# A change to a kernel

A Trainium2 kernel in raw Bass. Each change is traced through the code before it is run; then its result is given, and at the end why.

## The inputs

From the reference program:

~~~python
D_MODEL = 1024
BATCH = 1
SEQ = 256
DEPTH = 2
CHUNK = 64
HEAD_DIM = 64
BLOCK_Q = 128
EPS = 1e-6
A_HEADS = 8
A_KV_HEADS = 2
WINDOW = 128
WINDOW_CHUNKS = WINDOW // CHUNK
B_HEADS = 8
C_HEADS = 8
N_BRANCHES = 3
A_Q = A_HEADS * HEAD_DIM
A_KV = A_KV_HEADS * HEAD_DIM
B_W = B_HEADS * HEAD_DIM
C_W = C_HEADS * HEAD_DIM
IN_SIZES = (A_Q, A_KV, A_KV, B_W, B_W, B_W, B_HEADS, C_W, C_W, C_W, N_BRANCHES * D_MODEL)
IN_COLS = sum(IN_SIZES)
FORGET_OFF = A_Q + 2 * A_KV + 3 * B_W
PEER_HEADS = 8
PEER_NKEYS = 128
PEER_EXPERTS = PEER_NKEYS * PEER_NKEYS
PEER_DKEY = 128
PEER_TOPK = 16
PEER_BLOCK = 128
ADA_PARTS = 6
kernel_name = "chunk_causal_hybrid_gated_mixers_peer"
_drawn_inputs = setup_inputs
def setup_inputs(seed: int = 0) -> dict:
    key = jax.random.key(seed)
    ks = jax.random.split(key, 24)
    f32 = jnp.float32
    D, L = D_MODEL, DEPTH
    def nrm(k, shape, scale):
        return jax.random.normal(k, shape, f32) * scale
    col_scale = jnp.ones((IN_COLS,), f32).at[FORGET_OFF:FORGET_OFF + B_HEADS].set(0.1)
    return {
        'x': nrm(ks[0], (BATCH, SEQ, D), 1.0),
        'c': nrm(ks[1], (BATCH, D), 1.0),
        'w_ada': nrm(ks[2], (L, D, ADA_PARTS * D), 0.5 * D ** -0.5),
        'b_ada': nrm(ks[3], (L, ADA_PARTS * D), 0.02),
        'norm1_g': 1.0 + nrm(ks[4], (L, D), 0.02),
        'w_in': nrm(ks[5], (L, D, IN_COLS), D ** -0.5) * col_scale,
        'b_gate': nrm(ks[6], (L, N_BRANCHES, D), 0.02),
        'q_norm_a': 1.0 + nrm(ks[7], (L, HEAD_DIM), 0.02),
        'k_norm_a': 1.0 + nrm(ks[8], (L, HEAD_DIM), 0.02),
        'sinks': nrm(ks[9], (L, A_HEADS), 0.5),
        'q_norm_b': 1.0 + nrm(ks[10], (L, HEAD_DIM), 0.02),
        'k_norm_b': 1.0 + nrm(ks[11], (L, HEAD_DIM), 0.02),
        'b_forget': 2.0 + 4.0 * jax.random.uniform(ks[12], (L, B_HEADS), f32),
        'w_out_a': nrm(ks[13], (L, A_Q, D), A_Q ** -0.5),
        'w_out_b': nrm(ks[14], (L, B_W, D), B_W ** -0.5),
        'w_out_c': nrm(ks[15], (L, C_W, D), C_W ** -0.5),
        'w_out': nrm(ks[16], (L, D, D), D ** -0.5),
        'norm2_g': 1.0 + nrm(ks[17], (L, D), 0.02),
        'w_query': nrm(ks[18], (L, D, PEER_HEADS * PEER_DKEY), D ** -0.5),
        'q_norm_peer': 1.0 + nrm(ks[19], (L, PEER_DKEY), 0.02),
        'sub_keys_1': nrm(ks[20], (L, PEER_HEADS, PEER_NKEYS, PEER_DKEY // 2), (PEER_DKEY // 2) ** -0.5),
        'sub_keys_2': nrm(ks[21], (L, PEER_HEADS, PEER_NKEYS, PEER_DKEY // 2), (PEER_DKEY // 2) ** -0.5),
        'expert_u': nrm(ks[22], (L, PEER_EXPERTS, D), D ** -0.5),
        'expert_v': nrm(ks[23], (L, PEER_EXPERTS, D), 0.5),
    }
def setup_inputs(seed=0):
    import zlib
    import numpy as np
    out = dict(_drawn_inputs(seed))
    spreads = {}
    factors = {'norm1_g': 5.408,
     'b_gate': 8.0,
     'q_norm_a': 8.0,
     'k_norm_a': 8.0,
     'sinks': 7.264,
     'q_norm_b': 8.0,
     'k_norm_b': 8.0,
     'norm2_g': 3.197,
     'q_norm_peer': 3.22}
    for name, (base, spread) in spreads.items():
        noise = np.random.default_rng([zlib.crc32(name.encode()), seed]).standard_normal(out[name].shape)
        drawn = base * np.exp(spread * noise) if base else spread * noise
        out[name] = jnp.asarray(drawn.astype(out[name].dtype))
    for name, factor in factors.items():
        out[name] = (out[name] * factor).astype(out[name].dtype)
    return out
~~~

## The kernel

This version passes the check below. Parts that the changes do not touch are left out, as marked.

~~~python
import concourse.bass as bass
from concourse import mybir
from contextlib import ExitStack
DEPTH, SEQ, D = 2, 256, 1024
P = 128
KC = D // P
HD = 64
HEADS = 8
EPS = 1e-6
PEER_HEADS, TOPK, NKEYS = 8, 16, 128
NEG = -1e30
N_QKV = 32
N_GATE = 3 * KC
N_BR = 12
N_OUT = KC
N_QUERY = KC
N_PEER = 2 * NKEYS
EARLY = 88
BOTH = NKEYS - EARLY
T_GATE = N_QKV
T_BR = T_GATE + N_GATE
T_OUT = T_BR + N_BR
T_QUERY = T_OUT + N_OUT
T_PEER = T_QUERY + N_QUERY
T_BOTH = T_PEER + EARLY
T_DOWN = T_BOTH + 2 * BOTH
TILES = T_PEER + N_PEER
assert TILES == T_DOWN + EARLY
N_ADA = 6 * KC
ADA_FIRST = 2 * KC
ADA_QKV = 3 * KC
ADA_LATE = 3 * KC
ADA_GROUPS = N_ADA // 2
MG1, MS2, MC2, MG2, MS1, MC1 = (KC * n for n in range(6))
H_MERGED, H_2, H_READY = KC, KC + 1, 2 * KC + 1
HI_MERGED, HI_2, HI_READY = KC, 2 * KC, 3 * KC
M_MIX, M_MERGED, M_2, M_READY = KC, KC + 6, 2 * KC + 6, 3 * KC + 6
RAW = 4
SPLIT = 2
O_GATE = N_QKV
O_BR = O_GATE + N_GATE
O_OUT = O_BR + N_BR
O_QUERY = O_OUT + N_OUT
O_PEER = O_QUERY + N_QUERY
OUTS = O_PEER + NKEYS
QA, KA, VA, QB, KB, VB, FG, QC, KCT, VC = 0, 4, 5, 6, 10, 14, 18, 19, 23, 27
V_TILES = [VA] + [VB + i for i in range(4)] + [VC + i for i in range(4)]
PB_ADA, PG1, PG2, PBG = 0, 48, 56, 64
PQA, PKA, PQB, PKB, PQP, PSINK, PBF = 88, 89, 90, 91, 92, 93, 101
NPAR = 102
C_ID, C_ONE, C_IOTA, C_ZERO, C_EPS = 0, 128, 256, 384, 512
NCONST = 516
X_BLK, X_TRI, X_CM, X_BT = 0, 128, 256, 640
NMIX = 1024
def trunk(nc, stream, par_dram, const_dram, mix_dram, taba_dram, keys_dram, front_dram, ada_dram, x_dram, c_dram,
          out_dram):
    f32, f32r, u32 = mybir.dt.float32, mybir.dt.float32r, mybir.dt.uint32
    ALU, ACT, AX = mybir.AluOpType, mybir.ActivationFunctionType, mybir.AxisListType
    ctx = ExitStack()
    with ctx:
        def sb(name, shape, dt=f32):
            return ctx.enter_context(nc.sbuf_tensor(name, shape, dt))
        def sem(name):
            return ctx.enter_context(nc.semaphore(name))
# ... lines 65 to 82 left out
        idx2T = sb("idx2T", [P, SEQ])
# ... lines 84 to 86 left out
        onehot_b = w_hi.rearrange("p a b -> p (a b)").rearrange("p (r i) -> p r i", r=8)
# ... lines 88 to 91 left out
        iota = const[:, C_IOTA:C_IOTA + P]
# ... lines 93 to 96 left out
        arena = sb("arena", [P, NKEYS, SEQ])
        flat = arena[:, :, :].rearrange("p a b -> p (a b)")
        used = [0]
        def part(n):
            a = flat[:, used[0]:used[0] + n]
            used[0] += n
            return a
# ... lines 104 to 125 left out
        score = part(16 * 256).rearrange("p (u c) -> p u c", u=16)
        rest = part(2 * 128).rearrange("p (r c) -> p r c", r=2)
        cand = part(256)
        candr = part(256)
        sel_v = part(2 * 16).rearrange("p (n k) -> p n k", n=2)
        sel_i = part(16 * 32).rearrange("p (u n k) -> p u n k", u=16, n=2).bitcast(u32)
        top_s = part(16 * 16).rearrange("p (u k) -> p u k", u=16)
        top_p = part(16 * 16).rearrange("p (u k) -> p u k", u=16).bitcast(u32)
# ... lines 134 to 147 left out
        pj = [ctx.enter_context(nc.psum_tensor(f"pj{i}", [P, 512], f32)) for i in range(2)]
        wk = ctx.enter_context(nc.psum_tensor("wk", [P, 6, 512], f32))
        wkf = wk[:, :, :].rearrange("p b c -> p (b c)")
        F_BANK = (2, 4, 3, 5)
        def group_of(n):
            return arena[:, n, :] if isinstance(n, int) else arena[:, bass.ds(n, 1), :].squeeze(1)
# ... lines 154 to 165 left out
        tile_done = sem("tile_done")
        out_free = sem("out_free")
# ... lines 168 to 213 left out
        s_copied = sem("s_copied")
# ... lines 215 to 220 left out
        hot_b = sem("hot_b")
        hot_used = sem("hot_used")
        hot_dist = sem("hot_dist")
# ... lines 224 to 237 left out
        dve_step = sem("dve_step")
        def wait_alone(eng, s, value):
            eng.wait_ge(s, value)
            eng.sem_inc(waits_met, 1)
# ... lines 242 to 280 left out
        def _(act):
            def head(t, j):
                act.wait_ge(raw_loaded[j % RAW], 16 + load_count(t, j))
                act.wait_ge(tile_done, t + 1)
                nc.scalar.activation(hi[j % SPLIT][:, :], raw[j % RAW][:, :], ACT.Copy).then_inc(hi_done, 1)
            def load_count(t, j):
                return (t - (j % RAW)) * (16 // RAW)
            act.wait_ge(setup_loaded, 64)
            nc.scalar.activation(c_tmp[:, :], c_in[:, :], ACT.Exp, scale=-1.0).then_inc(c_exp, 1)
            with act.Fori(0, DEPTH) as l:
# ... lines 291 to 293 left out
                def link(ins):
                    ins.then_inc(act_step, 1)
                    n_link[0] += 1
                    act.wait_ge(act_step, n_link[0])
                def norm(n, sq):
                    act.wait_ge(ss_ready, 2 * l + n + 1)
                    link(nc.scalar.activation(rstd, wk[:, 0, 0:SEQ], ACT.Ln, bias=eps, scale=1.0 / D))
                    nc.scalar.activation(rstd, rstd, ACT.Exp, scale=-0.5).then_inc(rstd_ready, 1)
                    for k in range(KC):
                        shift = (MS1, MS2)[n] + k
                        act.wait_ge(h_ready, l * H_READY + ((0, H_2)[n] + k + 1))
                        nc.scalar.activation(mov_hi[:, k, :], sq[:, k, :], ACT.Identity,
                                             bias=mod[:, shift:shift + 1]).then_inc(h_hi, 1)
# ... lines 307 to 320 left out
                def gate(n):
                    t = L0 + (T_GATE + n)
                    head(t + 2, n + 2)
                    act.wait_ge(tile_done, t + 3)
                    nc.scalar.activation(projT[:, N_QKV + n, :], pj[n % 2][:, 0:SEQ], ACT.Identity,
                                         bias=par[:, PBG + n:PBG + n + 1]).then_inc(out_free, 1)
# ... lines 327 to 360 left out
                def stick_tail(h):
                    act.wait_ge(stick_arg, 8 * l + h + 1)
                    nc.scalar.activation(stick[:, h % 2, 2, :], stick[:, h % 2, 2, :], ACT.Exp)\
                        .then_inc(stick_exp, 1)
# ... lines 365 to 396 left out
                with act.Fori(0, N_OUT // 4) as i:
                    for j in range(4):
                        head(L0 + i * 4 + (T_OUT + 2 + j), j + 2)
                        act.wait_ge(out_free, l * OUTS + i * 4 + (O_OUT + 3 + j))
                        nc.scalar.activation(sq2[:, bass.ds(i * 4 + j, 1), :].squeeze(1),
                                             x[:, bass.ds(i * 4 + j, 1), :].squeeze(1), ACT.Square)\
                            .then_inc(sq_ready, 1)
                norm(1, sq2)
                with act.Fori(0, N_QUERY // 4) as i:
                    for j in range(4):
                        t = L0 + i * 4 + (T_QUERY + j)
                        head(t + 2, j + 2)
                        act.wait_ge(tile_done, t + 3)
                        nc.scalar.activation(queryT[:, bass.ds(i * 4 + j, 1), :].squeeze(1), pj[j % 2][:, 0:SEQ],
                                             ACT.Copy).then_inc(out_free, 1)
                act.wait_ge(out_free, l * OUTS + (O_PEER + 2))
                nc.scalar.activation(sq2, queryT, ACT.Square).then_inc(q_sq, 1)
                act.wait_ge(q_ss, l + 1)
                sqf = sq2.rearrange("p k s -> p (k s)")
                link(nc.scalar.activation(sqf, wkf[:, 0:2048], ACT.Ln, bias=eps, scale=1.0 / P))
                nc.scalar.activation(sqf, sqf, ACT.Exp, scale=-0.5).then_inc(q_rr, 1)
                for u in range(0, 16, 2):
                    act.wait_ge(s_ready, 16 * l + u + 2)
                    nc.scalar.activation(score[:, u:u + 2, :],
                                         wk[:, (u // 2) % 6, :].rearrange("p (u c) -> p u c", u=2), ACT.Copy)\
                        .then_inc(s_copied, 1)
                nc.scalar.preload_act_table(ACT.Gelu_apprx_tanh)
                with act.Fori(0, EARLY // 4) as i:
                    for j in range(4):
                        t = L0 + i * 4 + (T_PEER + j)
                        head(t + 2, j + 2)
                        act.wait_ge(tile_done, t + 3)
                        nc.scalar.activation(arena[:, bass.ds(i * 4 + j, 1), :].squeeze(1), pj[j % 2][:, 0:SEQ],
                                             ACT.Gelu_apprx_tanh).then_inc(out_free, 1)
                act.wait_ge(g_arg, l + 1)
                nc.scalar.activation(top_s, top_s, ACT.Exp).then_inc(g_exp, 1)
                nc.scalar.preload_act_table(ACT.Gelu_apprx_tanh)
                act.wait_ge(route_in, 6 * l + 6)
                def one_hot(pair):
                    act.wait_ge(hot_used, l * SEQ + pair * 8 + 4)
                    for r in range(4):
                        e = nc.scalar.activation(onehot_b[:, r, :], iota, ACT.Abs,
                                                 bias=idx2T[:, bass.ds(pair * 8 + r, 1)], scale=-1.0)
                    e.then_inc(hot_dist, 1)
                    act.wait_ge(hot_dist, l * (SEQ // 8) + pair + 1)
                    nc.scalar.activation(onehot_b[:, 0:4, :], onehot_b[:, 0:4, :].bitcast(f32),
                                         ACT.Relu, bias=1.0, scale=-1.0).then_inc(hot_b, 1)
                def copy_g(group, j):
                    act.wait_ge(g_times, l * (SEQ // 4) + group + 1)
                    nc.scalar.activation(
                        arena[:, EARLY:NKEYS, bass.ds(group * 4, 4)].rearrange("p i t -> p t i"),
                        wk[:, 2 + j, :].rearrange("p (t i) -> p t i", t=4)[:, :, EARLY:NKEYS],
                        ACT.Copy).then_inc(g_free, 1)
                one_hot(l * 0)
                with act.Fori(0, SEQ // 16 - 1) as i:
                    for q in range(4):
                        copy_g(i * 4 + q, q)
                        if q % 2 == 0:
                            one_hot(i * 2 + (q // 2 + 1))
                for q in range(4):
                    copy_g(l * 0 + (SEQ // 4 - 4 + q), q)
                    if q == 0:
                        one_hot(l * 0 + (SEQ // 8 - 1))
                def w_heads(n, s):
                    nc.scalar.activation(w_hi[:, s, :], group_of(n), ACT.Copy).then_inc(w_head, 1)
                act.wait_ge(g_free, l * (SEQ // 4) + (SEQ // 4 + 4))
                for n in range(3):
                    w_heads(n, n)
                with act.Fori(0, BOTH // 4) as i:
                    for j in range(4):
                        t = L0 + i * 8 + (T_BOTH + 2 * j)
                        head(t + 2, 2 * j + 2)
                        act.wait_ge(tile_done, t + 3)
                        nc.scalar.activation(act_g[:, j % 2, :], pj[j % 2][:, 0:SEQ], ACT.Gelu_apprx_tanh)\
                            .then_inc(out_free, 1)
                        w_heads(i * 4 + (j + 3), (j + 3) % 4)
                        head(t + 3, 2 * j + 3)
                act.wait_ge(w_made, (l + 1) * BOTH)
                with act.Fori(0, EARLY // 4 - 1) as i:
                    for j in range(4):
                        t = L0 + i * 4 + (T_DOWN + j)
                        head(t + 2, j + 2)
                        act.wait_ge(tile_done, t + 3)
                        w_heads(i * 4 + (BOTH + j + 3), (j + 3) % 4)
                t = L0 + TILES - 4
                head(t + 2, 2)
                act.wait_ge(tile_done, t + 3)
                w_heads(NKEYS - 1, 3)
                head(t + 3, 3)
                act.wait_ge(tile_done, L0 + TILES + 2)
                for e in range(2):
                    nc.scalar.activation(ftok[:, 1, e * 512:(e + 1) * 512], wk[:, 4 + e, :], ACT.Copy)\
                        .then_inc(f_tok2, 1)
        @block.vector
        def _(dve):
            setup = [0]
            def slink(ins):
                ins.then_inc(setup_step, 1)
                setup[0] += 1
                dve.wait_ge(setup_step, setup[0])
            def rest_of(t, j):
                dve.wait_ge(hi_done, t + 1)
                nc.vector.tensor_tensor(lo[j % SPLIT][:, :], raw[j % RAW][:, :], hi[j % SPLIT][:, :].bitcast(f32),
                                        ALU.subtract).then_inc(lo_done, 1)
# ... lines 501 to 507 left out
            def own_columns(own, src, cols, count):
                n = cols.shape[-1]
                nc.vector.tensor_tensor(own.rearrange("p (a b) -> p a b", a=n), src.rearrange("p (a b) -> p a b", a=n),
                                        ident.unsqueeze(1).to_broadcast([P, n, P]), ALU.mult).then_inc(mod_own, 1)
                dve.wait_ge(mod_own, count)
                nc.vector.tensor_reduce(cols, own.rearrange("p (a b) -> p a b", a=n), AX.X, ALU.add)\
                    .then_inc(mod_read, 1)
# ... lines 515 to 517 left out
            with dve.Fori(0, DEPTH) as l:
# ... lines 519 to 521 left out
                def link(ins):
                    ins.then_inc(dve_step, 1)
                    n_link[0] += 1
                    dve.wait_ge(dve_step, n_link[0])
                def norm(n, sq):
                    def scaled(k):
                        nc.vector.scalar_tensor_tensor(sq[:, k, :], x[:, k, :], amp[:, n, k:k + 1], rstd, ALU.mult,
                                                       ALU.mult).then_inc(h_ready, 1)
# ... lines 530 to 540 left out
                def modulation(used, count, group, cols):
                    dve.wait_ge(used, count)
                    own_columns(wk[:, 1, 256:512], wk[:, 1, 0:256], cols, l * ADA_GROUPS + group + 5)
# ... lines 544 to 559 left out
                def gate(n):
                    rest_of(L0 + (T_GATE + 2 + n), n + 2)
# ... lines 562 to 634 left out
                def stick_tail(h):
                    s = h % 2
                    dve.wait_ge(tail_ready, 8 * l + h + 1)
                    nc.vector.tensor_tensor(stick[:, s, 2, :], stick[:, s, 2, :], wk[:, s, 0:384],
                                            ALU.subtract).then_inc(stick_arg, 1)
                    dve.wait_ge(stick_exp, 8 * l + h + 1)
                    if h >= 2:
                        dve.wait_ge(pv_done, 24 * l + 16 + h - 1)
                    nc.vector.tensor_tensor(stick[:, s, 3, :], stick[:, s, 2, :], cmask,
                                            ALU.mult).then_inc(stick_ready, 1)
# ... lines 645 to 674 left out
                with dve.Fori(0, 3) as br:
                    dve.wait_ge(sigmoids, 3 * l + br + 1)
                    for j in range(4):
# ... lines 678 to 686 left out
                        nc.vector.tensor_tensor(merged[:, 2 * j:2 * j + 2, :], merged[:, 2 * j:2 * j + 2, :],
                                                gated[:, j % 2, :].rearrange("p (o s) -> p o s", o=2),
                                                ALU.add).then_inc(br_add, 1)
                        dve.wait_ge(br_add, n + 1)
                dve.sem_inc(h_ready, 1)
# ... lines 692 to 697 left out
                with dve.Fori(0, N_OUT // 4) as i:
                    for j in range(4):
                        t = L0 + i * 4 + (T_OUT + j)
                        rest_of(t + 2, j + 2)
                        dve.wait_ge(tile_done, t + 3)
                        xk = x[:, bass.ds(i * 4 + j, 1), :].squeeze(1)
                        nc.vector.scalar_tensor_tensor(xk, pj[j % 2][:, 0:SEQ], mod[:, bass.ds(i * 4 + (MG1 + j), 1)],
                                                       xk, ALU.mult, ALU.add).then_inc(out_free, 1)
                norm(1, sq2)
                with dve.Fori(0, N_QUERY // 4) as i:
# ... lines 708 to 712 left out
                early = [0]
                def split_early(n):
                    for _ in range(min(n, EARLY - early[0])):
                        j = early[0]
                        rest_of(L0 + (T_PEER + 2 + j), j + 2)
                        early[0] += 1
                for u in range(16):
                    if u % 2 == 0:
                        wait_alone(dve, s_copied, 8 * l + u // 2 + 1)
                    for n in range(2):
                        s = score[:, u, n * 128:(n + 1) * 128]
                        r = rest[:, n, 0:128]
                        link(nc.vector.max(sel_v[:, n, 0:8], s))
                        nc.vector.max_index(sel_i[:, u, n, 0:8], sel_v[:, n, 0:8], s)
                        link(nc.vector.match_replace(r, sel_v[:, n, 0:8], s, -3e38))
                        link(nc.vector.max(sel_v[:, n, 8:16], r))
                        nc.vector.max_index(sel_i[:, u, n, 8:16], sel_v[:, n, 8:16], r)
                        split_early(2 if n else 1)
                    c = cand
                    link(nc.vector.tensor_tensor(c.rearrange("p (a b) -> p a b", a=16),
                                                 sel_v[:, 0, :].unsqueeze(2).to_broadcast([P, 16, 16]),
                                                 sel_v[:, 1, :].unsqueeze(1).to_broadcast([P, 16, 16]), ALU.add))
                    link(nc.vector.max(top_s[:, u, 0:8], c))
                    nc.vector.max_index(top_p[:, u, 0:8], top_s[:, u, 0:8], c)
                    link(nc.vector.match_replace(candr, top_s[:, u, 0:8], c, -3e38))
                    link(nc.vector.max(top_s[:, u, 8:16], candr))
                    link(nc.vector.max_index(top_p[:, u, 8:16], top_s[:, u, 8:16], candr))
                    split_early(2 if u % 4 == 0 else 1)
                gs, gr = gsum[:, 0, :], gsum[:, 1, :]
                link(nc.vector.tensor_copy(gs, top_s[:, :, 0:1].squeeze(2)))
                nc.vector.tensor_tensor(top_s, top_s, gs.unsqueeze(2).to_broadcast([P, 16, 16]),
# ... lines 744 to 750 left out
                for n in range(2):
                    for b in range(2):
                        hot = pick.rearrange("p (c j) -> p c j", j=16)
                        pf = pos_f[:, n, b * 128:(b + 1) * 128]
                        split_early(5)
                        link(nc.vector.tensor_tensor(hot, pf.unsqueeze(2).to_broadcast([P, 128, 16]),
                                                     iota[:, 0:16].unsqueeze(1).to_broadcast([P, 128, 16]),
                                                     ALU.is_equal))
                        hot4 = pick.rearrange("p (u k j) -> p u k j", u=8, k=16)
                        link(nc.vector.tensor_tensor(
                            hot4, hot4, sel_if[:, b * 8:b * 8 + 8, n, :].unsqueeze(2).to_broadcast([P, 8, 16, 16]),
                            ALU.mult))
                        link(nc.vector.tensor_reduce(idx_tok[:, n, b * 128:(b + 1) * 128], hot, AX.X, ALU.add))
                split_early(EARLY)
                dve.wait_ge(g_exp, l + 1)
                link(nc.vector.tensor_reduce(gs, top_s, AX.X, ALU.add))
                link(nc.vector.reciprocal(gr, gs))
                nc.vector.tensor_tensor(top_s, top_s, gr.unsqueeze(2).to_broadcast([P, 16, 16]),
                                        ALU.mult).then_inc(route_ready, 1)
                for n, dst in enumerate((idx1T, idx2T, gateT)):
                    for b in range(2):
                        dve.wait_ge(route_tr, 6 * l + 2 * n + b + 1)
                        nc.vector.tensor_copy(dst[:, b * P:(b + 1) * P], wk[:, 2 * n + b, 0:P]).then_inc(route_in, 1)
                wait_alone(dve, route_in, 6 * l + 6)
                def one_hot(group, j):
                    dve.wait_ge(hot_used, l * SEQ + group * 4 + 4)
                    if j:
                        nc.vector.tensor_tensor(
                            onehot_b[:, 4:8, :], iota.unsqueeze(1).to_broadcast([P, 4, NKEYS]),
                            idx2T[:, bass.ds(group * 4, 4)].unsqueeze(2).to_broadcast([P, 4, NKEYS]),
                            ALU.is_equal)
                    for r in range(4):
                        nc.vector.tensor_scalar(onehot_a[:, 4 * j + r, :], iota, idx1T[:, bass.ds(group * 4 + r, 1)],
                                                gateT[:, bass.ds(group * 4 + r, 1)], ALU.is_equal,
                                                ALU.mult).then_inc(hot_a, 1)
                def times_g(group, j):
                    dve.wait_ge(hot_used, l * SEQ + group * 4 + 12)
                    a = arena[:, 0:EARLY, bass.ds(group * 4, 4)].rearrange("p i t -> p t i")
                    nc.vector.tensor_tensor(a, wk[:, 2 + j, :].rearrange("p (t i) -> p t i", t=4)[:, :, 0:EARLY], a,
                                            ALU.mult).then_inc(g_times, 1)
                dve.wait_ge(out_free, l * OUTS + (O_PEER + EARLY + 2))
                one_hot(l * 0, 0)
                with dve.Fori(0, ADA_LATE // 2) as i:
                    for q in range(4):
                        one_hot(i * 4 + (q + 1), (q + 1) % 2)
                        times_g(i * 4 + q, q)
                    modulation(late_used, l * (2 * ADA_LATE) + i * 4 + 6, i + ADA_QKV // 2,
                               mod[:, bass.ds(i * 2 + MG2, 2)])
                with dve.Fori(ADA_LATE // 2, SEQ // 16 - 1) as i:
                    for q in range(4):
                        one_hot(i * 4 + (q + 1), (q + 1) % 2)
                        times_g(i * 4 + q, q)
                for q in range(4):
                    if q < 3:
                        one_hot(l * 0 + (SEQ // 4 - 3 + q), (q + 1) % 2)
                    times_g(l * 0 + (SEQ // 4 - 4 + q), q)
                dve.wait_ge(mod_read, (l + 1) * ADA_GROUPS + 4)
                nc.vector.tensor_tensor(mod[:, MG2:MS1], mod[:, MG2:MS1], par[:, MG2:MS1], ALU.add)
                def w_rests(n, s, done):
                    dve.wait_ge(w_head, l * NKEYS + done)
                    nc.vector.tensor_tensor(w_lo[:, s, :], group_of(n), w_hi[:, s, :].bitcast(f32),
                                            ALU.subtract).then_inc(w_rest, 1)
# ... lines 813 to 815 left out
                with dve.Fori(0, BOTH // 4) as i:
                    for j in range(4):
                        t = L0 + i * 8 + (T_BOTH + 2 * j)
                        rest_of(t + 2, 2 * j + 2)
                        dve.wait_ge(out_free, l * OUTS + i * 4 + (O_PEER + EARLY + j + 3))
                        g = group_of(i * 4 + (EARLY + j))
                        nc.vector.tensor_tensor(g, act_g[:, j % 2, :], g, ALU.mult).then_inc(w_made, 1)
# ... lines 823 to 846 left out
        def _(pe):
            def product(out, w_h, w_l, m_h, m_l, first, last):
                pe.matmul(out, w_h, m_h, start=first, stop=False)
                pe.matmul(out, w_h, m_l, start=False, stop=False)
                return pe.matmul(out, w_l, m_h, start=False, stop=last)
            def chunk(j, k):
                return hi[j % SPLIT][:, k * P:(k + 1) * P], lo[j % SPLIT][:, k * P:(k + 1) * P]
# ... lines 854 to 859 left out
            def columns(out, tile, first_chunk, chunks):
                for k in range(chunks):
                    c = first_chunk + k
                    last = pe.matmul(out, c_tmp[:, c:c + 1].to_broadcast([P, P]), tile[:, k * 256:(k + 1) * 256],
                                     start=c == 0, stop=c == KC - 1)
                return last
# ... lines 866 to 873 left out
            with pe.Fori(0, DEPTH) as l:
                L0 = l * TILES
                def squares(n, sq, k):
                    pe.wait_ge(sq_ready, 2 * KC * l + (n * KC + k + 1))
                    last = pe.matmul(wk[:, 0, 0:SEQ], ones, sq[:, k, :], start=k == 0, stop=k == KC - 1)
                    if k == KC - 1:
                        last.then_inc(ss_ready, 1)
                def project(t, j, o, bank, chunks=None):
                    pe.wait_ge(lo_done, t + 1)
                    pe.wait_ge(out_free, l * OUTS + o + 1)
                    for k in range(KC):
                        if chunks is not None:
                            pe.wait_ge(mov_ready, l * M_READY + (chunks + k + 1))
                        last = product(pj[bank][:, 0:SEQ], *chunk(j, k), mov_hi[:, k, :], mov_lo[:, k, :],
                                       k == 0, k == KC - 1)
                    return last
# ... lines 890 to 903 left out
                def gate(n):
                    project(L0 + (T_GATE + n), n, O_GATE + n, n % 2).then_inc(tile_done, 1)
# ... lines 906 to 946 left out
                    def turn(h):
                        n = 8 * br + h
                        pe.wait_ge(prob_ready, 16 * l + n + 1)
                        if n >= 2:
                            pe.wait_ge(pt_copied, 16 * l + n - 1)
                        for c in range(3):
                            last = pe.transpose(wk[:, h % 2, c * P:(c + 1) * P], prob[:, h, c * P:(c + 1) * P], ident)
                        last.then_inc(ptr_ready, 1)
                    def values(h):
                        n = 8 * br + h
                        pe.wait_ge(pt_copied, 16 * l + n + 1)
                        if h == 0 and br:
                            pe.wait_ge(y_read, 3 * l + 1)
                        v = (h // 4) * HD if br == 0 else P + h * HD
                        o = slice(h * HD, (h + 1) * HD)
                        pt = probT[:, h % 2, :]
                        pe.matmul(wk[:, 4, o], pt[:, 0:P], vtok[:, 0, v:v + HD], start=True, stop=True)
                        pe.matmul(wk[:, 5, o], pt[:, P:2 * P], vtok[:, 0, v:v + HD], start=True, stop=False)
                        pe.matmul(wk[:, 5, o], pt[:, 2 * P:3 * P], vtok[:, 1, v:v + HD], start=False,
                                  stop=True).then_inc(pv_done, 1)
# ... lines 967 to 980 left out
                def logits(h):
                    if h >= 2:
                        pe.wait_ge(z_read, 8 * l + h - 1)
                    else:
                        pe.wait_ge(score_read, 16 * l + 16)
                        pe.wait_ge(pt_copied, 16 * l + 16)
                    o = (h % 2) * HD
                    q, k = projT[o:o + HD, QC + h // 2, :], projT[o:o + HD, KCT + h // 2, :]
                    z = wk[:, 2 + h % 2, :]
                    pe.matmul(z[:, 0:SEQ], k[:, 0:P], q, start=True, stop=True)
                    pe.matmul(z[:, SEQ:SEQ + P], k[:, P:2 * P], q[:, P:2 * P], start=True,
                              stop=True).then_inc(z_ready, 1)
                def tails(h):
                    pe.wait_ge(z_read, 8 * l + h + 1)
                    if h >= 2:
                        pe.wait_ge(stick_arg, 8 * l + h - 1)
                    t = wk[:, h % 2, :]
                    sp_ = stick[:, h % 2, 1, :]
                    pe.matmul(t[:, 0:P], tri, sp_[:, 0:P], start=True, stop=True)
                    pe.matmul(t[:, P:2 * P], tri, sp_[:, P:2 * P], start=True, stop=False)
                    pe.matmul(t[:, P:2 * P], ones, sp_[:, 2 * P:3 * P], start=False, stop=True)
                    pe.matmul(t[:, 2 * P:3 * P], tri, sp_[:, 2 * P:3 * P], start=True,
                              stop=True).then_inc(tail_ready, 1)
                def stick_values(h):
                    pe.wait_ge(stick_ready, 8 * l + h + 1)
                    if h == 0:
                        pe.wait_ge(y_read, 3 * l + 2)
                    v = P + 512 + h * HD
                    o = slice(h * HD, (h + 1) * HD)
                    a = stick[:, h % 2, 3, :]
                    pe.matmul(wk[:, 4, o], a[:, 0:P], vtok[:, 0, v:v + HD], start=True, stop=True)
                    pe.matmul(wk[:, 5, o], a[:, P:2 * P], vtok[:, 0, v:v + HD], start=True, stop=False)
                    pe.matmul(wk[:, 5, o], a[:, 2 * P:3 * P], vtok[:, 1, v:v + HD], start=False,
                              stop=True).then_inc(pv_done, 1)
# ... lines 1015 to 1032 left out
                for n in range(N_BR):
                    br, j = n // 4, n % 4
                    pe.wait_ge(lo_done, L0 + (T_BR + n + 1))
                    pe.wait_ge(out_free, l * OUTS + (O_BR + n + 1))
                    for o in range(2):
                        for k in range(4):
                            last = product(pj[j % 2][:, o * SEQ:(o + 1) * SEQ], *chunk(j, 4 * o + k),
                                           mov_hi[:, br * 4 + k, :], mov_lo[:, br * 4 + k, :], k == 0, k == 3)
                    last.then_inc(tile_done, 1)
                for k in range(N_OUT):
                    project(L0 + (T_OUT + k), k, O_OUT + k, k % 2, None if k else M_MERGED).then_inc(tile_done, 1)
                    if k:
                        squares(1, sq2, k - 1)
                squares(1, sq2, KC - 1)
                wait_alone(pe, rstd_ready, 2 * l + 2)
                with pe.Fori(0, N_QUERY // 4) as i:
                    for j in range(4):
                        project(L0 + i * 4 + (T_QUERY + j), j, i * 4 + (O_QUERY + j), j % 2,
                                None if j else M_2).then_inc(tile_done, 1)
                pe.wait_ge(q_sq, l + 1)
                pe.wait_ge(rstd_ready, 2 * l + 2)
# ... lines 1054 to 1058 left out
                for u in range(16):
                    b, h = u // 8, u % 8
                    if u >= 12 and u % 2 == 0:
                        pe.wait_ge(s_copied, 8 * l + u // 2 - 5)
                    pe.matmul(wk[:, (u // 2) % 6, (u % 2) * 256:(u % 2 + 1) * 256], queryT[:, h, b * P:(b + 1) * P],
                              skeys[:, h, :], start=True, stop=True).then_inc(s_ready, 1)
                with pe.Fori(0, EARLY // 4) as i:
                    for j in range(4):
                        project(L0 + i * 4 + (T_PEER + j), j, i * 4 + (O_PEER + j), j % 2).then_inc(tile_done, 1)
                pe.wait_ge(route_ready, l + 1)
                pe.wait_ge(s_copied, 8 * l + 8)
                tsf = top_s.rearrange("p u k -> p (u k)")
                for n, src in enumerate((idx_tok[:, 0, :], idx_tok[:, 1, :], tsf)):
                    for b in range(2):
                        pe.transpose(wk[:, 2 * n + b, 0:P], src[:, b * P:(b + 1) * P], ident).then_inc(route_tr, 1)
                wait_alone(pe, route_in, 6 * l + 6)
                def tokens(i, modulate):
                    for r in range(16):
                        pe.wait_ge(hot_a, l * SEQ + i * 16 + (r + 1))
                        if r % 8 == 0:
                            pe.wait_ge(hot_b, l * (SEQ // 8) + i * 2 + (r // 8 + 1))
                        if r % 4 == 0:
                            pe.wait_ge(g_free, l * (SEQ // 4) + i * 4 + (r // 4 + 1))
                        pe.matmul(wk[:, 2 + r // 4, (r % 4) * P:(r % 4 + 1) * P], onehot_a[:, r % 8, :],
                                  onehot_b[:, r % 8, :].bitcast(f32), start=True, stop=True).then_inc(hot_used, 1)
                        if modulate and r % 4 == 3:
                            q = r // 4
                            pe.wait_ge(late_loaded[q % 2], l * (ADA_LATE * 16) + i * 32 + 16 * (q // 2 + 1))
                            if q == 0:
                                pe.wait_ge(mod_read, l * ADA_GROUPS + i + (ADA_QKV // 2 + 4))
                            columns(wk[:, 1, 0:256], ada_late[:, q % 2, :], 2 * q, 2).then_inc(late_used, 1)
# ... lines 1090 to 1093 left out
                def down(t, j, n, s, last_group=False):
                    pe.wait_ge(lo_done, t + 1)
                    pe.wait_ge(w_rest, l * NKEYS + n + 1)
                    vh, vl = hi[j % SPLIT], lo[j % SPLIT]
                    for b in range(2):
                        wh, wl = w_hi[:, s, b * P:(b + 1) * P], w_lo[:, s, b * P:(b + 1) * P]
                        for e in range(2):
                            last = product(wk[:, 2 + 2 * b + e, :], wh, wl, vh[:, e * 512:(e + 1) * 512],
                                           vl[:, e * 512:(e + 1) * 512], False, last_group)
                    last.then_inc(tile_done, 1)
                pe.wait_ge(g_free, l * (SEQ // 4) + (SEQ // 4 + 4))
                for c in range(4):
# ... lines 1106 to 1125 left out
def _rows(w):
    k, n = w.shape[0] // P, w.shape[1] // P
    return w.reshape(k, P, n, P).transpose(2, 1, 0, 3).reshape(n, P, k * P)
# ... lines 1129 to 1177 left out
    before = (r[:, None] < r[None]).astype(np.float32)
# ... lines 1179 to 1198 left out
def kernel(**inputs):
    import numpy as np
    import concourse.bacc as bacc
    from concourse.bass_utils import run_bass_kernel_spmd
    arrays = {k: np.ascontiguousarray(v) for k, v in _lay_out(np, {k: np.asarray(v) for k, v in inputs.items()}).items()}
    nc = bacc.Bacc("TRN2", target_bir_lowering=False, num_devices=1)
    args = [nc.dram_tensor("in_" + n, a.shape, mybir.dt.float32, kind="ExternalInput").ap() for n, a in arrays.items()]
    out = nc.dram_tensor("out", (P, KC, SEQ), mybir.dt.float32, kind="ExternalOutput").ap()
    trunk(nc, *args, out)
    r = run_bass_kernel_spmd(nc, [{"in_" + n: a for n, a in arrays.items()}], core_ids=[0])
    got = r.results[0]["out"]
    return got.transpose(2, 1, 0).reshape(1, SEQ, D)
~~~

## The check

Each version is built for the chip and then run in the instruction-level simulator with its race detector on. The run must end, and the outputs must be finite and agree with the reference within bounds. A version can fail by a data race, a semaphore race, a deadlock, NaN or inf, wrong values, a read of memory that it has not written, or a refusal by the build. The simulator fills memory that was never written with NaN and refuses most reads of bytes that still belong to an earlier tile.

## Change 1, to the kernel above

~~~diff
--- before.py
+++ after.py
@@ -16,6 +16,8 @@
 N_QUERY = KC
 N_PEER = 2 * NKEYS
 EARLY = 88
+EXP_AT = EARLY - 8
+ROUTE_AT = EARLY - 4
 BOTH = NKEYS - EARLY
 T_GATE = N_QKV
 T_BR = T_GATE + N_GATE
@@ -32,6 +34,7 @@
 ADA_LATE = 3 * KC
 ADA_GROUPS = N_ADA // 2
 MG1, MS2, MC2, MG2, MS1, MC1 = (KC * n for n in range(6))
+HOT_B = 3 * SEQ // 16
 H_MERGED, H_2, H_READY = KC, KC + 1, 2 * KC + 1
 HI_MERGED, HI_2, HI_READY = KC, 2 * KC, 3 * KC
 M_MIX, M_MERGED, M_2, M_READY = KC, KC + 6, 2 * KC + 6, 3 * KC + 6
@@ -127,7 +130,7 @@
         rest = part(2 * 128).rearrange("p (r c) -> p r c", r=2)
         cand = part(256)
         candr = part(256)
-        sel_v = part(2 * 16).rearrange("p (n k) -> p n k", n=2)
+        sel_v = part(4 * 16).rearrange("p (r n k) -> p r n k", r=2, n=2)
         sel_i = part(16 * 32).rearrange("p (u n k) -> p u n k", u=16, n=2).bitcast(u32)
         top_s = part(16 * 16).rearrange("p (u k) -> p u k", u=16)
         top_p = part(16 * 16).rearrange("p (u k) -> p u k", u=16).bitcast(u32)
@@ -421,25 +424,32 @@
                                          wk[:, (u // 2) % 6, :].rearrange("p (u c) -> p u c", u=2), ACT.Copy)\
                         .then_inc(s_copied, 1)
                 nc.scalar.preload_act_table(ACT.Gelu_apprx_tanh)
-                with act.Fori(0, EARLY // 4) as i:
-                    for j in range(4):
-                        t = L0 + i * 4 + (T_PEER + j)
-                        head(t + 2, j + 2)
-                        act.wait_ge(tile_done, t + 3)
-                        nc.scalar.activation(arena[:, bass.ds(i * 4 + j, 1), :].squeeze(1), pj[j % 2][:, 0:SEQ],
-                                             ACT.Gelu_apprx_tanh).then_inc(out_free, 1)
+                def early_group(i, j):
+                    t = L0 + i * 4 + (T_PEER + j)
+                    head(t + 2, j + 2)
+                    act.wait_ge(tile_done, t + 3)
+                    nc.scalar.activation(arena[:, bass.ds(i * 4 + j, 1), :].squeeze(1), pj[j % 2][:, 0:SEQ],
+                                         ACT.Gelu_apprx_tanh).then_inc(out_free, 1)
+                with act.Fori(0, EXP_AT // 4) as i:
+                    for j in range(4):
+                        early_group(i, j)
+                nc.scalar.preload_act_table_set("natural_log_exp_and_others")
                 act.wait_ge(g_arg, l + 1)
                 nc.scalar.activation(top_s, top_s, ACT.Exp).then_inc(g_exp, 1)
                 nc.scalar.preload_act_table(ACT.Gelu_apprx_tanh)
+                with act.Fori(EXP_AT // 4, EARLY // 4) as i:
+                    for j in range(4):
+                        early_group(i, j)
                 act.wait_ge(route_in, 6 * l + 6)
-                def one_hot(pair):
-                    act.wait_ge(hot_used, l * SEQ + pair * 8 + 4)
+                def one_hot(group, q, i):
+                    slot = q % 2 * 4
+                    act.wait_ge(hot_used, l * SEQ + group * 4 + 4)
                     for r in range(4):
-                        e = nc.scalar.activation(onehot_b[:, r, :], iota, ACT.Abs,
-                                                 bias=idx2T[:, bass.ds(pair * 8 + r, 1)], scale=-1.0)
+                        e = nc.scalar.activation(onehot_b[:, slot + r, :], iota, ACT.Abs,
+                                                 bias=idx2T[:, bass.ds(group * 4 + r, 1)], scale=-1.0)
                     e.then_inc(hot_dist, 1)
-                    act.wait_ge(hot_dist, l * (SEQ // 8) + pair + 1)
-                    nc.scalar.activation(onehot_b[:, 0:4, :], onehot_b[:, 0:4, :].bitcast(f32),
+                    act.wait_ge(hot_dist, l * HOT_B + i * 3 + (q + 1))
+                    nc.scalar.activation(onehot_b[:, slot:slot + 4, :], onehot_b[:, slot:slot + 4, :].bitcast(f32),
                                          ACT.Relu, bias=1.0, scale=-1.0).then_inc(hot_b, 1)
                 def copy_g(group, j):
                     act.wait_ge(g_times, l * (SEQ // 4) + group + 1)
@@ -447,16 +457,17 @@
                         arena[:, EARLY:NKEYS, bass.ds(group * 4, 4)].rearrange("p i t -> p t i"),
                         wk[:, 2 + j, :].rearrange("p (t i) -> p t i", t=4)[:, :, EARLY:NKEYS],
                         ACT.Copy).then_inc(g_free, 1)
-                one_hot(l * 0)
+                one_hot(l * 0, 0, l * 0)
+                one_hot(l * 0 + 1, 1, l * 0)
                 with act.Fori(0, SEQ // 16 - 1) as i:
                     for q in range(4):
+                        if q != 1:
+                            one_hot(i * 4 + (q + 2), (q + 2) % 4, i + (q + 2) // 4)
                         copy_g(i * 4 + q, q)
-                        if q % 2 == 0:
-                            one_hot(i * 2 + (q // 2 + 1))
                 for q in range(4):
+                    if q == 0:
+                        one_hot(l * 0 + (SEQ // 4 - 2), 2, l * 0 + (SEQ // 16 - 1))
                     copy_g(l * 0 + (SEQ // 4 - 4 + q), q)
-                    if q == 0:
-                        one_hot(l * 0 + (SEQ // 8 - 1))
                 def w_heads(n, s):
                     nc.scalar.activation(w_hi[:, s, :], group_of(n), ACT.Copy).then_inc(w_head, 1)
                 act.wait_ge(g_free, l * (SEQ // 4) + (SEQ // 4 + 4))
@@ -716,28 +727,56 @@
                         j = early[0]
                         rest_of(L0 + (T_PEER + 2 + j), j + 2)
                         early[0] += 1
-                for u in range(16):
-                    if u % 2 == 0:
-                        wait_alone(dve, s_copied, 8 * l + u // 2 + 1)
-                    for n in range(2):
-                        s = score[:, u, n * 128:(n + 1) * 128]
-                        r = rest[:, n, 0:128]
-                        link(nc.vector.max(sel_v[:, n, 0:8], s))
-                        nc.vector.max_index(sel_i[:, u, n, 0:8], sel_v[:, n, 0:8], s)
-                        link(nc.vector.match_replace(r, sel_v[:, n, 0:8], s, -3e38))
-                        link(nc.vector.max(sel_v[:, n, 8:16], r))
-                        nc.vector.max_index(sel_i[:, u, n, 8:16], sel_v[:, n, 8:16], r)
-                        split_early(2 if n else 1)
-                    c = cand
-                    link(nc.vector.tensor_tensor(c.rearrange("p (a b) -> p a b", a=16),
-                                                 sel_v[:, 0, :].unsqueeze(2).to_broadcast([P, 16, 16]),
-                                                 sel_v[:, 1, :].unsqueeze(1).to_broadcast([P, 16, 16]), ALU.add))
-                    link(nc.vector.max(top_s[:, u, 0:8], c))
-                    nc.vector.max_index(top_p[:, u, 0:8], top_s[:, u, 0:8], c)
-                    link(nc.vector.match_replace(candr, top_s[:, u, 0:8], c, -3e38))
-                    link(nc.vector.max(top_s[:, u, 8:16], candr))
-                    link(nc.vector.max_index(top_p[:, u, 8:16], top_s[:, u, 8:16], candr))
-                    split_early(2 if u % 4 == 0 else 1)
+                def step(ins):
+                    ins.then_inc(dve_step, 1)
+                    n_link[0] += 1
+                    return n_link[0]
+                done = None
+                for u in range(17):
+                    halves = []
+                    if u < 16:
+                        if u % 2 == 0:
+                            wait_alone(dve, s_copied, 8 * l + u // 2 + 1)
+                        for n in range(2):
+                            halves.append((score[:, u, n * 128:(n + 1) * 128], rest[:, n, 0:128],
+                                           sel_v[:, u % 2, n, :], sel_i[:, u, n, :]))
+                    if done is not None:
+                        v, ts, tp_ = sel_v[:, (u - 1) % 2], top_s[:, u - 1, :], top_p[:, u - 1, :]
+                        dve.wait_ge(dve_step, done)
+                        add = step(nc.vector.tensor_tensor(cand.rearrange("p (a b) -> p a b", a=16),
+                                                           v[:, 0, :].unsqueeze(2).to_broadcast([P, 16, 16]),
+                                                           v[:, 1, :].unsqueeze(1).to_broadcast([P, 16, 16]), ALU.add))
+                    first = [step(nc.vector.max(v8[:, 0:8], sc)) for sc, _, v8, _ in halves]
+                    split_early(1)
+                    if done is not None:
+                        dve.wait_ge(dve_step, add)
+                        top = step(nc.vector.max(ts[:, 0:8], cand))
+                    if halves:
+                        dve.wait_ge(dve_step, first[1])
+                        removed = [step(nc.vector.match_replace(r, v8[:, 0:8], sc, -3e38)) for sc, r, v8, _ in halves]
+                    split_early(1)
+                    if done is not None:
+                        dve.wait_ge(dve_step, top)
+                        top = step(nc.vector.match_replace(candr, ts[:, 0:8], cand, -3e38))
+                        nc.vector.max_index(tp_[:, 0:8], ts[:, 0:8], cand)
+                    split_early(1)
+                    if halves:
+                        dve.wait_ge(dve_step, removed[1])
+                        second = [step(nc.vector.max(v8[:, 8:16], r)) for _, r, v8, _ in halves]
+                    if done is not None:
+                        dve.wait_ge(dve_step, top)
+                        top = step(nc.vector.max(ts[:, 8:16], candr))
+                    for sc, _, v8, i8 in halves:
+                        nc.vector.max_index(i8[:, 0:8], v8[:, 0:8], sc)
+                    split_early(1)
+                    if halves:
+                        dve.wait_ge(dve_step, second[1])
+                        for _, r, v8, i8 in halves:
+                            done = step(nc.vector.max_index(i8[:, 8:16], v8[:, 8:16], r))
+                    if u:
+                        dve.wait_ge(dve_step, top)
+                        top = step(nc.vector.max_index(tp_[:, 8:16], ts[:, 8:16], candr))
+                dve.wait_ge(dve_step, top)
                 gs, gr = gsum[:, 0, :], gsum[:, 1, :]
                 link(nc.vector.tensor_copy(gs, top_s[:, :, 0:1].squeeze(2)))
                 nc.vector.tensor_tensor(top_s, top_s, gs.unsqueeze(2).to_broadcast([P, 16, 16]),
@@ -752,7 +791,7 @@
                     for b in range(2):
                         hot = pick.rearrange("p (c j) -> p c j", j=16)
                         pf = pos_f[:, n, b * 128:(b + 1) * 128]
-                        split_early(5)
+                        split_early(min(3, EXP_AT - early[0]))
                         link(nc.vector.tensor_tensor(hot, pf.unsqueeze(2).to_broadcast([P, 128, 16]),
                                                      iota[:, 0:16].unsqueeze(1).to_broadcast([P, 128, 16]),
                                                      ALU.is_equal))
@@ -761,20 +800,23 @@
                             hot4, hot4, sel_if[:, b * 8:b * 8 + 8, n, :].unsqueeze(2).to_broadcast([P, 8, 16, 16]),
                             ALU.mult))
                         link(nc.vector.tensor_reduce(idx_tok[:, n, b * 128:(b + 1) * 128], hot, AX.X, ALU.add))
-                split_early(EARLY)
+                split_early(EXP_AT - early[0])
                 dve.wait_ge(g_exp, l + 1)
                 link(nc.vector.tensor_reduce(gs, top_s, AX.X, ALU.add))
                 link(nc.vector.reciprocal(gr, gs))
                 nc.vector.tensor_tensor(top_s, top_s, gr.unsqueeze(2).to_broadcast([P, 16, 16]),
                                         ALU.mult).then_inc(route_ready, 1)
+                split_early(ROUTE_AT - early[0])
                 for n, dst in enumerate((idx1T, idx2T, gateT)):
                     for b in range(2):
                         dve.wait_ge(route_tr, 6 * l + 2 * n + b + 1)
                         nc.vector.tensor_copy(dst[:, b * P:(b + 1) * P], wk[:, 2 * n + b, 0:P]).then_inc(route_in, 1)
+                split_early(EARLY)
                 wait_alone(dve, route_in, 6 * l + 6)
-                def one_hot(group, j):
+                def one_hot(group, q):
                     dve.wait_ge(hot_used, l * SEQ + group * 4 + 4)
-                    if j:
+                    j = q % 2
+                    if q == 3:
                         nc.vector.tensor_tensor(
                             onehot_b[:, 4:8, :], iota.unsqueeze(1).to_broadcast([P, 4, NKEYS]),
                             idx2T[:, bass.ds(group * 4, 4)].unsqueeze(2).to_broadcast([P, 4, NKEYS]),
@@ -792,17 +834,17 @@
                 one_hot(l * 0, 0)
                 with dve.Fori(0, ADA_LATE // 2) as i:
                     for q in range(4):
-                        one_hot(i * 4 + (q + 1), (q + 1) % 2)
+                        one_hot(i * 4 + (q + 1), (q + 1) % 4)
                         times_g(i * 4 + q, q)
                     modulation(late_used, l * (2 * ADA_LATE) + i * 4 + 6, i + ADA_QKV // 2,
                                mod[:, bass.ds(i * 2 + MG2, 2)])
                 with dve.Fori(ADA_LATE // 2, SEQ // 16 - 1) as i:
                     for q in range(4):
-                        one_hot(i * 4 + (q + 1), (q + 1) % 2)
+                        one_hot(i * 4 + (q + 1), (q + 1) % 4)
                         times_g(i * 4 + q, q)
                 for q in range(4):
                     if q < 3:
-                        one_hot(l * 0 + (SEQ // 4 - 3 + q), (q + 1) % 2)
+                        one_hot(l * 0 + (SEQ // 4 - 3 + q), q + 1)
                     times_g(l * 0 + (SEQ // 4 - 4 + q), q)
                 dve.wait_ge(mod_read, (l + 1) * ADA_GROUPS + 4)
                 nc.vector.tensor_tensor(mod[:, MG2:MS1], mod[:, MG2:MS1], par[:, MG2:MS1], ALU.add)
@@ -1062,7 +1104,7 @@
                         pe.wait_ge(s_copied, 8 * l + u // 2 - 5)
                     pe.matmul(wk[:, (u // 2) % 6, (u % 2) * 256:(u % 2 + 1) * 256], queryT[:, h, b * P:(b + 1) * P],
                               skeys[:, h, :], start=True, stop=True).then_inc(s_ready, 1)
-                with pe.Fori(0, EARLY // 4) as i:
+                with pe.Fori(0, ROUTE_AT // 4) as i:
                     for j in range(4):
                         project(L0 + i * 4 + (T_PEER + j), j, i * 4 + (O_PEER + j), j % 2).then_inc(tile_done, 1)
                 pe.wait_ge(route_ready, l + 1)
@@ -1071,12 +1113,14 @@
                 for n, src in enumerate((idx_tok[:, 0, :], idx_tok[:, 1, :], tsf)):
                     for b in range(2):
                         pe.transpose(wk[:, 2 * n + b, 0:P], src[:, b * P:(b + 1) * P], ident).then_inc(route_tr, 1)
+                for j in range(EARLY - ROUTE_AT):
+                    project(L0 + (T_PEER + ROUTE_AT + j), j, O_PEER + ROUTE_AT + j, j % 2).then_inc(tile_done, 1)
                 wait_alone(pe, route_in, 6 * l + 6)
                 def tokens(i, modulate):
                     for r in range(16):
                         pe.wait_ge(hot_a, l * SEQ + i * 16 + (r + 1))
-                        if r % 8 == 0:
-                            pe.wait_ge(hot_b, l * (SEQ // 8) + i * 2 + (r // 8 + 1))
+                        if r % 4 == 0 and r < 12:
+                            pe.wait_ge(hot_b, l * HOT_B + i * 3 + (r // 4 + 1))
                         if r % 4 == 0:
                             pe.wait_ge(g_free, l * (SEQ // 4) + i * 4 + (r // 4 + 1))
                         pe.matmul(wk[:, 2 + r // 4, (r % 4) * P:(r % 4 + 1) * P], onehot_a[:, r % 8, :],
~~~

### Trace

1. The hunks in diff order.
- New constants `EXP_AT` = 80, `ROUTE_AT` = 84, `HOT_B` = 48.
- `sel_v` grows to 64 words in `arena`, indexed by `u % 2`; later parts move 32 words.
- ACT: the early loop splits at group 80 around the `Exp` of `top_s`; adds `preload_act_table_set`.
- ACT `one_hot`: three groups of four tokens per 16, `onehot_b` slots 0:4 and 4:8; `hot_used`, `hot_dist`, `hot_b`.
- ACT loop: `one_hot` now precedes `copy_g`.
- DVE top-k is pipelined on `dve_step`; `split_early` calls move.
- DVE `split_early` around `g_exp`, `route_tr`, `route_in`; `one_hot` writes `onehot_b[:, 4:8]` only for `q == 3`.
- PE: the early loop ends at 84; four `project` calls follow the transposes; `hot_b` waits change.

2. Do the ACT counts match the PE counts? ACT builds group g = 4i + q for q in 0, 1, 2. The prologue builds groups 0 and 1, waiting `hot_dist` 1 and 2. Trip i = 0 builds group 2 (count 3), group 4 (`(q + 2) % 4` = 0, block 1, count 4) and group 5 (count 5). Trip 7 gives groups 30, 32, 33 with counts 24, 25, 26. Trip 14 gives 58, 60, 61 with 45, 46, 47. The epilogue gives 62 with 15·3 + 3 = 48 = `HOT_B`. PE waits `hot_b` for `i * 3 + r // 4 + 1` at r = 0, 4, 8, the same numbers. At r = 12 it relies on `hot_a`, incremented by later DVE instructions than the `is_equal` write, as the odd groups did before.

3. Slot reuse of `onehot_b`. Group g uses slot g % 2 · 4. The passing wait for pair p was `pair * 8 + 4` with group 2p, which equals `group * 4 + 4`; DVE uses the same form. `times_g` needs group g finished at `group * 4 + 12`, so `hot_used` carries an offset of 8, seeded in left-out lines. Hence `group * 4 + 4` means 4g − 4 matmuls done, which is group g − 2 complete, the last reader of that slot. ACT group 5 overwrites slot 4, written by DVE for group 3. Its wait at 24 means 16 matmuls, so group 3 was consumed. DVE group 3 waits at 16, after the reads of group 1. Closed by `act.wait_ge(hot_used, l * SEQ + group * 4 + 4)`.

4. Does the moved `one_hot` close a cycle? ACT order: oh(0), oh(1), oh(2), copy(0), copy(1), oh(4), copy(2), oh(5), copy(3). oh(g + 2) needs PE group g, and `copy_g(g)` already needs it through `g_times`. PE group g waits `g_free` g + 1; the wait `(SEQ // 4 + 4)` shows an offset of 4, so it needs copy(g − 4), issued earlier. PE group 1 needs oh(1), whose wait at 8 is met by the seed. DVE `times_g(g)` needs only PE group g. No cycle appears.

5. `onehot_b` aliases `w_hi`. Slots 4:8 are now first written by ACT, after `route_in` and after the last early group, where DVE wrote them before after `out_free`. The last PE readers of `w_hi` are the branch products of this layer (`mov_hi[:, br * 4 + k, :]` with br = 2), ordered by `act.wait_ge(tile_done, t + 3)` in `early_group`. The output dtype equals that of slots 0:4, so the operand is legal for ACT. `idx2T` is written before `route_in` reaches 6l + 6.

6. DVE read-after-write. The Trainium skill, VectorE: DVE Perf Modes, states that a same-engine read of a fresh write needs a semaphore. Trip u = 0: `first` steps 1, 2; wait 2; `removed` 3, 4; wait 4; `second` 5, 6; wait 6; `done` = 8. Trip u = 1: wait 8, `add` 9 reads `sel_v[:, 0]`; `first` 10, 11 write `sel_v[:, 1]`; wait `add` before the max of `cand`; wait `top` before `match_replace` into `candr`; wait `top` before the max of `candr`; wait `top` before the last `max_index`. Trip 16 has no halves and runs only the candidate chain on `sel_v[:, 1]`, `top_s[:, 15]`. Every read has its wait, and `dve.wait_ge(dve_step, top)` closes the chain before `gs`.

7. DVE write-after-read. `rest`: the readers at trip u − 1 are covered by `done`. `candr`: the last `max_index` of trip u − 1 has a step lower than the `top` awaited before the next `match_replace`. `cand`: the unstepped `max_index(tp_[:, 0:8], …)` precedes `done` on the queue. `sel_v[:, u % 2]`: `add` of trip u − 1 read it and was awaited. Unstepped `max_index` calls followed by an awaited later step match the old code; the engine's queue is strict FIFO. `dve_step` has one incrementing engine, and its reset lies in left-out lines and follows `n_link`.

8. The `split_early` budget. Call j issues `rest_of` for tile `T_PEER + 2 + j`. The top-k loop makes 4 × 17 = 68 calls, and the pick loop adds at most 3 × 4 = 12, giving at most 80. Lines 744 to 750 are left out; the `min` keeps further calls at or under 80 unless those lines alone add more than 12. ACT iteration j issues `head(t + 2)`, so iterations 0 to 79 supply exactly rests 0 to 79. ACT iteration 79 needs tile 79 done, which needs rest 77, issued before `g_exp`. `g_arg` is raised before the pick loop. Then `Exp` runs, and DVE passes `g_exp`.

9. Groups 80 to 87. DVE raises `route_ready`, then rests 80 to 83 (tiles 82 to 85). ACT head 83 follows iteration 82, which needs PE tile 82, needing rest 80; PE runs tiles 0 to 83 before waiting `route_ready`. The transposes follow, DVE copies six blocks, then rests 84 to 87. PE tiles 84 and 85 have their `lo` already; 86 and 87 need rests 84 and 85. ACT iteration 84 needs tile 84, and head 85 follows. All progress. Index j = 84 + j keeps the residues mod 4 and mod 2, so `chunk(j, k)` and bank `j % 2` agree with ACT.

10. PSUM. Tiles 84 to 87 write `pj`, while DVE reads `wk` banks 0 to 5. They are separate tensors and separate banks.

11. `arena` aliasing. Early groups 0 to 87 fill words below 88·256 = 22528, while `score`, `top_s` and `idx_tok` stay live. The old code already ran those groups against the top-k, so these parts lie beyond them; the 32-word shift moves `top_s` further up. The total is left out, so the end at 32768 words cannot be summed; the growth is 128 bytes. `copy_g` into groups 88 to 127 still follows `g_times`. ACT groups 80 to 87 precede `times_g` through `out_free`, target `O_PEER + EARLY + 2`.

12. Tables. `natural_log_exp_and_others` holds exp according to the Trainium skill, ScalarE: Activation LUTs. The Gelu table is preloaded again before the second loop. The method `preload_act_table_set` is not defined in the printed lines.

13. Weighing. Counts, slot reuse and progress all close on printed lines. The open risks are the new builder call, the arena end, and the unstepped `max_index` reads. The riskiest new access is ACT overwriting `onehot_b[:, 4:8]` shared with DVE, closed by `act.wait_ge(hot_used, l * SEQ + group * 4 + 4)`. The forecast is a pass.

Verdict before the run: it passes the check (chance of passing: 77 in 100).

### Result

The version passed the check.

## Why change 1 passed

A near version deadlocked:

~~~text
DeadlockException: Deadlock detected!
simulate(): machine quiescent with 7 timeline(s) still parked — deadlock:
  Core 0: ACT waits for PE, PE waits for DVE, DVE waits for ACT.
  The program has branches, so an instruction said to be still to come may never run.
  Core 0: ACT is stuck at I-1219 (Activation, kernel.py:288): tile_done (Sem120) is 170 and must be >= 171. PE I-4484 (Matmult, kernel.py:894) adds 1 on each pass of its loop, and PE is stuck in that loop at I-6927; 79 more instructions would add to it.
[cut]
~~~

From that version to this one:

~~~diff
--- before.py
+++ after.py
@@ -777,5 +777,4 @@
                         dve.wait_ge(dve_step, top)
                         top = step(nc.vector.max_index(tp_[:, 8:16], ts[:, 8:16], candr))
-                    split_early(u % 2)
                 dve.wait_ge(dve_step, top)
                 gs, gr = gsum[:, 0, :], gsum[:, 1, :]
@@ -793,5 +792,5 @@
                         hot = pick.rearrange("p (c j) -> p c j", j=16)
                         pf = pos_f[:, n, b * 128:(b + 1) * 128]
-                        split_early(5)
+                        split_early(min(3, EXP_AT - early[0]))
                         link(nc.vector.tensor_tensor(hot, pf.unsqueeze(2).to_broadcast([P, 128, 16]),
                                                      iota[:, 0:16].unsqueeze(1).to_broadcast([P, 128, 16]),
~~~

The fragile place is how many `rest_of` calls DVE issues before it raises `route_ready`. The rule comes from the code: PE stops after `ROUTE_AT` = 84 early tiles at `pe.wait_ge(route_ready, l + 1)`, so at most 84 calls may precede that increment.

Call 84 (counting from 0) waits on `hi_done` for tile `T_PEER + 86`. That tile's `head` waits `tile_done` at `t + 1`. `T_PEER` is 84, so the value is 171, reached only when tile `T_PEER + 84` finishes, after the transposes.

The near version made 68 + 8 = 76 calls in the top-k loop through `split_early(u % 2)`. Then `split_early(5)` ran four times, capped only at `EARLY` = 88, so call 84 came before `route_ready`. The message fits: `tile_done` is 170 (168 tiles plus an inferred offset of 2) and ACT needs 171 at I-1219. The cut message does not print the other two waits; in the printed code PE's next wait after those tiles is `route_ready`, and DVE's call 84 waits on `hi_done`, which closes the reported cycle.

In the earlier kernel `split_early(5)` was safe, because PE ran all 88 tiles before that wait. Here `split_early(min(3, EXP_AT - early[0]))` holds the count at 80. By count, that cap would also hold with `split_early(u % 2)` kept (not run).

On a chip. No chip run of this version is shown, and a pass in the simulator leaves that open.

The trace in hindsight. Steps 8 and 9 decided it: 80 calls before `route_ready`, calls 80 to 83 after it, calls 84 to 87 after the `route_in` copies. Neither step states the binding limit of 84, nor that `head` itself waits on `tile_done`. Step 13 ranked `onehot_b[:, 4:8]` riskiest; the near version broke at `split_early`. Steps 3 and 4 inferred the offsets 8 and 4 from left-out seeds. Steps 7, 8 and 11 rested partly on left-out lines, and step 12 on an unprinted method. The run settles `preload_act_table_set`, the end of `arena` and the unstepped `max_index` calls for the build and simulator only.

To carry over. When a PE wait on a DVE signal moves earlier inside a tile pipeline that DVE also feeds, count the pipeline steps DVE issues before raising that signal. Each must be reachable with only the tiles PE completes before its wait, including the `tile_done` wait inside ACT's `head`.
